# A change to a kernel

A Trainium2 kernel in Tile. Each change is traced through the code before it is run; then its result is given, and at the end why.

## The inputs

From the reference program:

~~~python
D_MODEL = 2048
BATCH = 1
SEQ = 256
DEPTH = 1
SSM_WIDTH = D_MODEL // 2
SSM_GROUP = 16
SSM_GROUPS = SSM_WIDTH // SSM_GROUP
SSM_STATE = 64
DT_MIN = 0.001
DT_MAX = 0.1
ATTN_HEADS = 8
HEAD_DIM = 128
ATTN_WIDTH = ATTN_HEADS * HEAD_DIM
MOBA_BLOCK = 256
MOBA_TOPK = 3
Q_BLOCK = 128
REL_BUCKETS = 32
REL_MAX_DIST = 128
D_FF = 4 * D_MODEL
N_MOD = 6
EPS = 1e-6
NEG_INF = -1e30
IN_WIDTH = SSM_WIDTH + 3 * ATTN_WIDTH + 2 * D_MODEL
kernel_name = "hybrid_s5_moba_gated_block"
_drawn_inputs = setup_inputs
def setup_inputs(seed: int = 0) -> dict:
    key = jax.random.key(seed)
    ks = jax.random.split(key, 24)
    f32 = jnp.float32
    nrm = lambda k, shape, s: jax.random.normal(k, shape, f32) * s
    n_idx = jnp.arange(SSM_STATE, dtype=f32)
    a_re = -0.5 + nrm(ks[4], (DEPTH, SSM_GROUPS, SSM_STATE), 0.01)
    a_im = math.pi * n_idx + nrm(ks[5], (DEPTH, SSM_GROUPS, SSM_STATE), 0.01)
    log_dt = jax.random.uniform(ks[6], (DEPTH, SSM_GROUPS), f32,
                                math.log(DT_MIN), math.log(DT_MAX))
    return {
        "x": nrm(ks[0], (BATCH, SEQ, D_MODEL), 1.0),
        "c": nrm(ks[1], (BATCH, D_MODEL), 1.0),
        "rel_bias": nrm(ks[2], (REL_BUCKETS, ATTN_HEADS), 0.5),
        "w_ada": nrm(ks[3], (DEPTH, D_MODEL, N_MOD * D_MODEL), 0.5 * D_MODEL ** -0.5),
        "b_ada": nrm(ks[7], (DEPTH, N_MOD * D_MODEL), 0.02),
        "norm_mix_g": 1.0 + nrm(ks[8], (DEPTH, D_MODEL), 0.02),
        "w_in": nrm(ks[9], (DEPTH, D_MODEL, IN_WIDTH), D_MODEL ** -0.5),
        "ssm_a_re": a_re,
        "ssm_a_im": a_im,
        "ssm_log_dt": log_dt,
        "ssm_b_re": nrm(ks[10], (DEPTH, SSM_GROUPS, SSM_STATE, SSM_GROUP), (2 * SSM_GROUP) ** -0.5),
        "ssm_b_im": nrm(ks[11], (DEPTH, SSM_GROUPS, SSM_STATE, SSM_GROUP), (2 * SSM_GROUP) ** -0.5),
        "ssm_c_re": nrm(ks[12], (DEPTH, SSM_GROUPS, SSM_GROUP, SSM_STATE), (2 * SSM_STATE) ** -0.5),
        "ssm_c_im": nrm(ks[13], (DEPTH, SSM_GROUPS, SSM_GROUP, SSM_STATE), (2 * SSM_STATE) ** -0.5),
        "ssm_d": nrm(ks[14], (DEPTH, SSM_WIDTH), 1.0),
        "w_glu": nrm(ks[15], (DEPTH, SSM_WIDTH, SSM_WIDTH), SSM_WIDTH ** -0.5),
        "b_glu": nrm(ks[16], (DEPTH, SSM_WIDTH), 0.02),
        "w_proj_ssm": nrm(ks[17], (DEPTH, SSM_WIDTH, D_MODEL), SSM_WIDTH ** -0.5),
        "w_proj_attn": nrm(ks[18], (DEPTH, ATTN_WIDTH, D_MODEL), ATTN_WIDTH ** -0.5),
        "w_out": nrm(ks[19], (DEPTH, D_MODEL, D_MODEL), D_MODEL ** -0.5),
        "norm_mlp_g": 1.0 + nrm(ks[20], (DEPTH, D_MODEL), 0.02),
        "w_ff1": nrm(ks[21], (DEPTH, D_MODEL, D_FF), D_MODEL ** -0.5),
        "w_ff2": nrm(ks[22], (DEPTH, D_FF, D_MODEL), D_FF ** -0.5),
        "norm_final_g": 1.0 + nrm(ks[23], (D_MODEL,), 0.02),
    }
def setup_inputs(seed=0):
    import zlib
    import numpy as np
    out = dict(_drawn_inputs(seed))
    spreads = {}
    factors = {'rel_bias': 3.412,
     'norm_mix_g': 8.0,
     'ssm_a_re': 64.0,
     'ssm_a_im': 64.0,
     'ssm_log_dt': 64.0,
     'ssm_b_re': 64.0,
     'ssm_b_im': 64.0,
     'ssm_c_re': 64.0,
     'ssm_c_im': 64.0,
     'w_glu': 2.732,
     'b_glu': 64.0,
     'norm_mlp_g': 6.184,
     'norm_final_g': 8.323}
    for name, (base, spread) in spreads.items():
        noise = np.random.default_rng([zlib.crc32(name.encode()), seed]).standard_normal(out[name].shape)
        drawn = base * np.exp(spread * noise) if base else spread * noise
        out[name] = __import__('jax').numpy.asarray(drawn.astype(out[name].dtype))
    for name, factor in factors.items():
        out[name] = (out[name] * factor).astype(out[name].dtype)
    return out
~~~

## The kernel

This version passes the check below. Parts that the changes do not touch are left out, as marked.

~~~python
import math
from contextlib import ExitStack, nullcontext
import numpy as np
import concourse.bacc as bacc
import concourse.bass as bass
import concourse.tile as tile
from concourse import mybir
from concourse.bass_utils import run_bass_kernel_spmd as _run
from concourse.masks import make_identity
F32 = mybir.dt.float32
F32R = mybir.dt.float32r
I32 = mybir.dt.int32
AF = mybir.ActivationFunctionType
OP = mybir.AluOpType
AX = mybir.AxisListType
P = 128
S = 256
D = 2048
KT = D // P
DFF = 8192
H = 8
EPS = 1e-6
NEG = -1e30
MAGIC = 12582912.0
LOG2E = 1.4426950408889634
LN2H = 0.693145751953125
LN2L = math.log(2.0) - LN2H
INV2PI = 1.0 / (2.0 * math.pi)
PI1 = 6.28125
PI2 = float(np.float32(np.round((2 * math.pi - PI1) * 2.0 ** 20) / 2.0 ** 20))
PI3 = 2 * math.pi - PI1 - PI2
SIN2PI = 2.0 * math.pi * (1.0 - 2.0 ** -21)
GELU_A = math.sqrt(0.044715)
GELU_B = math.sqrt(2.0 / math.pi)
VL = 383
OFF = 300
HOT = 4000
OF1 = 3000
SR1 = .27
# ... lines 40 to 57 stand in the diff
TW = 3
TF = 3
def _bucket_onehot():
    d = np.arange(256)
    nf = np.maximum(d, 1).astype(np.float32)
    large = 16 + (np.log(nf / np.float32(16)) / np.float32(math.log(8.0)) * np.float32(16)).astype(np.int32)
    b = np.where(d < 16, d, np.minimum(large, 31))
    oh = np.zeros((32, VL), np.float32)
    oh[b, 255 - d] = 1.0
    return oh
class Kern:
    def __init__(self, ctx, tc, a, out):
        self.tc, self.nc, self.a, self.out = tc, tc.nc, a, out
        e = ctx.enter_context
        self.cp = e(tc.tile_pool(name="cp", bufs=1))
        self.big = e(tc.tile_pool(name="big", bufs=1))
        self.wp = e(tc.tile_pool(name="wp", bufs=3))
        self.ps = e(tc.tile_pool(name="ps", bufs=1, space=bass.MemoryType.PSUM))
        self.dr = e(tc.tile_pool(name="dr", bufs=1, space=bass.MemoryType.DRAM))
        self.lanes = {}
# ... lines 78 to 89 stand in the diff
        return self.bank(name) if self.early else self.aux(name)
    def slot(self, tag, shape, dt=F32, name=None):
        return self.big.tile(shape, dt, name=name or tag, tag=tag, bufs=1)
    def after(self, ins=None):
        return self.tc.issue_after(ins.ins) if ins else nullcontext()
    def pin(self, ins):
        return self.tc.keep_in_program_order(ins)
    def idle(self, n):
        o = self.aux("unread")[:, 0:S]
        for _ in range(n):
            with self.after(self.adac):
                self.nc.tensor.matmul(o, self.whi[:, 0:P], self.whi[:, 0:S], start=True, stop=True)
    def lane(self, name, jobs, rate, credit=0.0):
        self.lanes[name] = [list(jobs), rate, credit]
    def pace(self, name, rate):
        self.lanes[name][1] = rate
    def step(self):
        for ln in self.lanes.values():
            ln[2] = min(ln[2] + ln[1], 3.0)
            while ln[0] and ln[2] >= 1.0:
                ln[2] -= 1.0
                ln[0].pop(0)()
    def flush(self, *names):
        for n in names or list(self.lanes):
            while self.lanes[n][0]:
                self.lanes[n][0].pop(0)()
    def load(self, src, kt, c0):
        w = self.wp.tile([P, 1024], F32, name="wraw", tag="wraw", bufs=7)
        if isinstance(kt, list):
            rows = src[kt[0] * P:(kt[0] + 2) * P, c0:c0 + 512].rearrange("(k p) c -> p k c", p=P)
            self.last = self.nc.sync.dma_start(w.rearrange("p (k c) -> p k c", k=2), rows)
        else:
            self.last = self.nc.sync.dma_start(w, src[kt * P:(kt + 1) * P, c0:c0 + 1024])
        return w
    def split(self, hi, lo, src):
        with self.after(self.hgate):
            h = self.nc.scalar.copy(hi, src)
        with self.after(self.gate):
            s = self.nc.vector.tensor_sub(lo, src, hi.bitcast(F32))
        self.done.append((s, h))
        return s
    def stream(self, src, kts, c0, homes=()):
        homes = list(homes)
        for kt in kts:
            with self.tc.high_priority(offset=OFF):
                w = self.load(src, kt, c0)
                if homes:
                    hi, lo = homes.pop(0)
                else:
                    hi = self.wp.tile([P, 1024], F32R, name="whi", tag="whi", bufs=4)
                    lo = self.wp.tile([P, 1024], F32R, name="wlo", tag="wlo", bufs=4)
                self.gate, self.hgate = self.gates.pop(0) if self.gates else (None, None)
                self.split(hi, lo, w)
                self.gate = self.hgate = None
            if not isinstance(kt, list):
                self.want(kt)
            yield kt, hi, lo
# ... lines 147 to 153 stand in the diff
            if i in mid:
                mid[i]()
            for blk in range(8):
                o = banks[blk // 2][:, (blk % 2) * S:(blk % 2 + 1) * S]
                c = slice(blk * P, (blk + 1) * P)
                st, sp = i == 0 and blk % 2 == 0, i == n - 1
                nc.tensor.matmul(o, hi[:, c], xh[:, kx, :], start=st, stop=False, skip_group_check=True)
                nc.tensor.matmul(o, hi[:, c], xl[:, kx, :], start=False, stop=False, skip_group_check=True)
                self.mm = nc.tensor.matmul(o, lo[:, c], xh[:, kx, :], start=False, stop=sp, skip_group_check=True)
                if blk == 3:
                    self.mid = self.mm
            self.whi = hi
# ... lines 166 to 172 stand in the diff
            for blk in range(4):
                for k, kt in enumerate(ks):
                    c = slice(512 * k + blk * P, 512 * k + (blk + 1) * P)
                    nc.tensor.matmul(banks[blk], hi[:, c], x2[:, :, kt, :], start=i + k == 0, stop=False,
                                     skip_group_check=True)
                    self.mm = nc.tensor.matmul(banks[blk][:, S:2 * S], lo[:, c], x2[:, 0, kt, :], start=False,
                                               stop=i == n - 1 and k == 1, skip_group_check=True)
# ... lines 180 to 186 stand in the diff
            u = (i,) + unit
            held.append(u)
            for t in range(2):
                if t and n - tail <= i < n - 1:
                    continue
                tk = slice(t * P, (t + 1) * P)
                for s in range(2):
                    o = banks[t * 2 + s]
                    c = slice(s * 512, (s + 1) * 512)
                    for q, kt, hi, lo in held if t else [u]:
                        kx = kt - koff
                        with self.after(prev if tail > 1 and i == n - 1 and t + s else None):
                            nc.tensor.matmul(o, xh[:, kx, tk], hi[:, c], start=q == 0, stop=False)
                            nc.tensor.matmul(o, xl[:, kx, tk], hi[:, c], start=False, stop=False)
                            self.mm = last = nc.tensor.matmul(o, xh[:, kx, tk], lo[:, c], start=False, stop=q == n - 1)
                    prev = last
                if t:
                    held = []
        return banks
    def ada_first(self, j, kt, done, home=None, gate=None):
        nc = self.nc
        n = 4 * (1 - j) + kt
        st = {}
        def load(i):
            if home is None:
                w = st[i] = self.wp.tile([P, 1024], F32, name="wraw", tag="wraw", bufs=7)
            else:
                w = st[i] = home[i]
            with self.after(self.last):
                ld = nc.sync.dma_start(w, self.a["wan"][j, kt, i])
            if self.early or home is not None:
                self.last = ld
        def total(i):
            w = st.pop(i).rearrange("p (k n) -> p k n", k=8)
            if i == 0:
                st["p"] = self.aux("adap")
            p = st["p"][:, 0:P]
            with self.after(None if self.early else gate):
                for k in range(8):
                    q = 32 * (k % 4)
                    m = nc.tensor.matmul(p[q:q + 32, :], self.cz[:, 8 * i + k, :], w[:, k, :], start=i == 0 and k < 4,
                                     stop=i == 1 and k > 3, tile_position=(0, q), skip_group_check=True)
            if i == 1:
                acc = self.s4[:, 512 + P * n:640 + P * n]
                self.acopy = nc.scalar.copy(acc, p)
                st["acc"], st["last"] = acc, m
        def fold(gate=None):
            pc = self.tmp("adac")
            with self.after(gate):
                self.adac = nc.tensor.matmul(pc[:, 0:1], st["acc"], self.ones[:, 0:1], start=True, stop=True)
            done(pc[:, 0:1])
        return ([(lambda i=i: load(i), lambda i=i: total(i)) for i in range(2)], fold, lambda: st["last"])
    def ada_job(self, vec, k0, n, done, ring=None):
        nc, v = self.nc, self.nc.vector
        pc = self.cp.tile([P, 2 * n], F32, name="pc", tag=f"pc{n}", bufs=3)
        st = {}
        def load(i):
            w = st[i] = ring.pop(0) if ring else self.wp.tile([P, 1024], F32, name="wraw", tag="wraw", bufs=7)
# ... lines 245 to 263 left out
            w = st[i] = self.wp.tile([P, 1024], F32, name="wraw", tag="wraw", bufs=7)
# ... lines 265 to 319 left out
    def ada_bcast(self, cols, dst, gate=None):
        p = self.aux("adab")
# ... lines 322 to 325 left out
        self.nc.scalar.copy(dst, p)
# ... lines 327 to 357 left out
    def load_x(self):
        self.x = self.slot("X16", [P, 2, D], name="x")
# ... lines 360 to 363 left out
    def rstd(self, ss, n, name):
# ... lines 365 to 368 left out
        nc.vector.tensor_scalar(v, ss, 1.0 / D, EPS, op0=OP.mult, op1=OP.add)
# ... lines 370 to 373 left out
        self.rs_last = nc.vector.scalar_tensor_tensor(s, t, 1.5, s, op0=OP.add, op1=OP.mult)
        return s
    def norm1(self):
        nc, v = self.nc, self.nc.vector
        x = self.x
        p = self.aux("ss")
# ... lines 380 to 387 left out
        v.tensor_scalar(w, p[:, 0:S], 1.0 / D, EPS, op0=OP.mult, op1=OP.add)
# ... lines 389 to 392 left out
        v.scalar_tensor_tensor(s, u, 1.5, s, op0=OP.add, op1=OP.mult)
# ... lines 394 to 397 left out
    def make_h1(self, k0, A, B, n=2):
# ... lines 399 to 404 left out
        self.split(self.ah[:, k0:k0 + n, :], self.al[:, k0:k0 + n, :], h[:, 0:n, :])
    def bias_prep(self):
# ... lines 407 to 413 left out
        p = self.aux("bv")
# ... lines 415 to 428 left out
    def bias_load(self):
# ... lines 430 to 432 left out
        for g in range(4):
            src = bass.AP(tensor=s.tensor, offset=s.offset + (P - 1 - 32 * g) * H,
                          ap=[[3 * P * H - H, 32], [1, S * H]])
            self.nc.gpsimd.dma_start(tz[32 * g:32 * g + 32], src)
    def exp_acc(self, x, name):
# ... lines 438 to 442 left out
        v.tensor_scalar(nn, xc, LOG2E, MAGIC, op0=OP.mult, op1=OP.add)
        v.tensor_scalar(nn, nn, MAGIC, None, op0=OP.subtract)
        v.scalar_tensor_tensor(r, nn, -LN2H, xc, op0=OP.mult, op1=OP.add)
        v.scalar_tensor_tensor(r, nn, -LN2L, r, op0=OP.mult, op1=OP.add)
        v.tensor_scalar(q, r, 1.0 / 5040, None, op0=OP.mult)
        for k in (720, 120, 24, 6, 2, 1):
            v.scalar_tensor_tensor(q, q, 1.0 / k, r, op0=OP.add, op1=OP.mult)
        v.tensor_scalar(n1, nn, 0.5, MAGIC, op0=OP.mult, op1=OP.add)
        v.tensor_scalar(n1, n1, MAGIC, None, op0=OP.subtract)
        v.tensor_sub(nn, nn, n1)
        for s, k in ((s1, n1), (s2, nn)):
            v.tensor_scalar(s, k, 127.0, MAGIC, op0=OP.add, op1=OP.add)
# ... lines 455 to 457 left out
    def ssm_params(self):
# ... lines 459 to 461 left out
        are, aim, ldt = par[:, 0:32], par[:, 32:64], par[:, 64:96]
        qq, s1, s2, _ = self.exp_acc(ldt, "dt")
        dt = tmp(0)
        v.scalar_tensor_tensor(dt, qq, 1.0, s1, op0=OP.add, op1=OP.mult)
# ... lines 466 to 472 left out
        v.scalar_tensor_tensor(mag, qq, 1.0, s1, op0=OP.add, op1=OP.mult)
# ... lines 474 to 476 left out
        v.scalar_tensor_tensor(em1, ss, -1.0, em1, op0=OP.add, op1=OP.add)
        n = tmp(5)
        r = tmp(6)
        v.tensor_scalar(n, th, INV2PI, MAGIC, op0=OP.mult, op1=OP.add)
        v.tensor_scalar(n, n, MAGIC, None, op0=OP.subtract)
        v.scalar_tensor_tensor(r, n, -PI1, th, op0=OP.mult, op1=OP.add)
        v.scalar_tensor_tensor(r, n, -PI2, r, op0=OP.mult, op1=OP.add)
        v.scalar_tensor_tensor(r, n, -PI3, r, op0=OP.mult, op1=OP.add)
# ... lines 485 to 487 left out
        v.tensor_scalar(n, self.g, MAGIC, MAGIC, op0=OP.add, op1=OP.subtract)
# ... lines 489 to 530 left out
    def ssm_load_bc(self):
        self.cmp = self.slot("S5", [P, 4, 32, 16], name="cmp")
# ... lines 533 to 537 left out
    def ssm_cc(self):
        self.drain(8)
# ... lines 540 to 566 left out
    def ssm_build1(self, part):
        c = self.cmp
        if part == 1:
            self.drain(5)
# ... lines 571 to 575 left out
        elif part < 3:
# ... lines 577 to 580 left out
    def ssm_build2(self, i, b):
        nc = self.nc
        self.VT = self.bp.rearrange("p i j s c -> p i j (s c)")
        p = self.aux("trv")
# ... lines 585 to 589 left out
        nc.scalar.copy(self.VT[:, i, 8 * b:8 * b + 8, :], p.rearrange("q (k n) -> q k n", n=64))
# ... lines 591 to 597 left out
    def ssm_build4(self):
# ... lines 599 to 604 left out
        def spread(b):
            nr = self.tt[:, b % 2].rearrange("p (i j s c) -> p i j s c", i=2, s=4, c=16)
            for i in range(2):
                nc.scalar.copy(nr[:, i], self.cmp[:, 2 + i, 8 * b:8 * b + 8, None, :].to_broadcast([P, 8, 4, 16]))
        def block(b):
            nr = self.tt[:, b % 2].rearrange("p (i j s c) -> p i j s c", i=2, s=4, c=16)
            js = slice(8 * b, 8 * b + 8)
            p = self.aux("rk")
# ... lines 613 to 620 left out
            for s in range(4):
                o = self.RT[:, js, 16 * s:64]
                v.scalar_tensor_tensor(o, pv[:, :, 0:64 - 16 * s], self.rmask[:, s:s + 1], o, op0=OP.mult, op1=OP.add)
# ... lines 624 to 636 left out
    def pairs(self, kts):
        return [kts[i:i + 2] for i in range(0, len(kts), 2)]
    def make_h(self, x, kts, A, B, gate=None, to=None):
        nc = self.nc
        self.h_lo = []
        ah, al = to or (self.ah, self.al)
        for ks in self.pairs(kts):
# ... lines 644 to 650 left out
            for k, kt in enumerate(ks):
                if B is None:
# ... lines 653 to 657 left out
            self.h_lo.append(self.split(ah[:, o, :], al[:, o, :], h[:, 0:len(ks), :]))
    def attn1(self, h):
        nc, v = self.nc, self.nc.vector
        s = self.asc[:, h % 2, 0:384]
        qT, kT = self.qk[:, 0, h, :], self.qk[:, 1, h, :]
        p = self.aux("sco")
# ... lines 664 to 666 left out
        v.scalar_tensor_tensor(s[:, 0:128], p[:, 0:128], scale, self.tz[:, 128:256, h], op0=OP.mult, op1=OP.add)
        v.scalar_tensor_tensor(s[:, 128:384], p[:, 128:384], scale, self.tz[:, :, h], op0=OP.mult, op1=OP.add)
# ... lines 669 to 676 left out
    def attn2(self, h):
        nc = self.nc
        s, pT = self.asc[:, h % 2, 0:384], self.asc[:, h % 2, 384:768]
        p2 = self.aux("ptr")
        for i in range(3):
            nc.tensor.transpose(p2[:, i * P:(i + 1) * P], s[:, i * P:(i + 1) * P], self.ident)
        nc.scalar.copy(pT, p2[:, 0:384])
    def attn3(self, h):
        nc = self.nc
        pT = self.asc[:, h % 2, 384:768]
        p3 = self.aux("pav")
# ... lines 688 to 691 left out
        nc.scalar.copy(self.yatt[:, h, :], p3[:, 0:S])
# ... lines 693 to 711 left out
    def hop_in(self):
        self.U2 = self.slot("S4", [P, 4, 512], name="u2")
        self.hop(False, self.nc.gpsimd)
    def hop_out(self):
        self.yT = self.slot("S3", [P, 4, 8, 64], name="yT")
        self.hop(True, self.nc.gpsimd)
    def ssm_start(self):
        self.rw = self.slot("SV", [P, 4, 512], name="rw")
        self.sri = self.slot("S3", [P, 2, 2, 512], name="sri")
# ... lines 721 to 734 left out
    def ssm_in(self, b, tabs):
# ... lines 736 to 739 left out
        pr, pi = self.aux("vr"), self.aux("vi")
# ... lines 741 to 755 left out
    def ssm_scan(self, b):
# ... lines 757 to 760 left out
        for w in (wr, wi):
            v.tensor_tensor_scan(w, dk, w, 0.0, op0=OP.mult, op1=OP.add)
# ... lines 763 to 771 left out
    def ssm_ys(self, b):
        nc = self.nc
        p = self.aux("ys")
# ... lines 775 to 785 left out
        nc.scalar.copy(self.U2[:, b, :], p)
    def ssm_gelu(self):
        nc, v = self.nc, self.nc.vector
        for h in range(4):
# ... lines 790 to 793 left out
            v.scalar_tensor_tensor(t, t, 1.0, y, op0=OP.add, op1=OP.mult)
# ... lines 795 to 797 left out
    def body(self):
        nc, a, v = self.nc, self.a, self.nc.vector
        with self.hot():
            self.s4 = self.slot("S4", [P, 2048], name="s4")
# ... lines 802 to 809 left out
            x = self.x = self.slot("X16", [P, KT, S], name="xt")
            for i in range(4):
                nc.sync.dma_start(x[:, 4 * i:4 * i + 4, :], a["xt"][:, 4 * i:4 * i + 4, :])
            self.cz = self.tz0[:, 1536:2048].rearrange("p (k m) -> p k m", k=KT)
# ... lines 814 to 822 left out
        A1, B1 = self.col("A1", KT), self.col("B1", KT)
        A2, B2 = self.col("A2", KT), self.col("B2", KT)
        def fin_scale(vec, A, g, k0, n):
            s = slice(k0, k0 + n)
            def f(acc):
                v.tensor_add(A[:, s], acc, self.bada[vec][:, s])
                v.scalar_tensor_tensor(A[:, s], A[:, s], 1.0, g()[:, s], op0=OP.add, op1=OP.mult)
# ... lines 830 to 851 left out
        win = a["w_in"][0]
        with self.tc.high_priority(offset=OF1):
            self.norm1()
            a2 = self.slot("A2", [P, 2, KT, S], F32R, name="ah")
            self.ah, self.al = a2[:, 0], a2[:, 1]
            parts0 = modn(0)
            for units, fold, last in parts0:
                for ld, tot in units:
                    ld()
            totals(parts0)
            self.scale1(0, n=1)
            self.make_h1(0, A1, B1, 1)
            self.gates = [(None, self.acopy)]
            for i in range(4):
                self.ada_bcast(rc[:, 4 * i:4 * i + 4], self.cb[:, i * 512:(i + 1) * 512])
            self.ssm_params()
        hv, hq = [self.slot(n, [P, 4, 1024], name="ahm") for n in ("VT", "QT")]
        h4 = [self.slot(n, [P, 2, 1024], name="ahs") for n in ("RT", "S5")]
        regs = [h[:, i, :] for h in (hv, hq) for i in range(4)]
        homes = {1: regs[0:4], 2: regs[4:8], 3: [h[:, i, :] for h in h4 for i in range(2)]}
        def follow(kt):
            def f():
                with self.tc.high_priority(offset=OF1):
                    parts = modn(kt, homes[kt], (self.mid, self.mm))
                    for units, fold, last in parts:
                        for ld, tot in units:
                            ld()
                    self.scale1(kt, n=1)
                    totals(parts)
                    self.idle(8)
                    self.make_h1(kt, A1, B1, 1)
                    self.gates = [(None, self.acopy)] + ([(None, self.done[-1][1])] * 3 if kt == 3 else [])
            return f
        self.early = False
        self.qk = self.slot("S1", [P, 2, 8, S], name="qk")
        self.v = self.slot("SV", [P, 2, 1024], name="v")
        self.uT = self.slot("S3", [P, 4, 8, 64], name="uT")
        def qk_evac(i, banks, add):
            for b in range(4):
                d = self.qk[:, i, 2 * b:2 * b + 2, :]
                src = banks[b].rearrange("p (k s) -> p k s", s=S)
                if add:
                    v.tensor_add(d, d, src)
                else:
                    nc.scalar.copy(d, src)
        def v_evac(banks, add):
            for b in range(4):
                d = self.v[:, b // 2, (b % 2) * 512:(b % 2 + 1) * 512]
                if add:
                    v.tensor_add(d, d, banks[b])
                else:
                    nc.scalar.copy(d, banks[b])
        def u_evac(banks, add):
            for b in range(4):
                d = self.uT[:, :, 2 * b:2 * b + 2, :]
                src = banks[b].rearrange("p (k c s) -> p s k c", k=2, s=4)
                if add:
                    v.tensor_add(d, d, src)
                else:
# ... lines 911 to 927 stand in the diff
            v.tensor_add(s, acc, self.bada[vec][:, 4 * ch:4 * ch + 4])
            return s
        def fin_g1(ch):
            def f(acc):
                g1t[ch] = gcol(2, ch, acc)
            return f
        def g1_row(ch):
            while ch not in g1t:
                self.lanes["ada"][0].pop(0)()
            if ch == 0:
                g1t["t"] = self.slot("S4", [P, D], name="g1b")
# ... lines 939 to 945 stand in the diff
            elif which == 2:
# ... lines 947 to 952 stand in the diff
        def hjob(k0):
            def f():
                self.make_h1(k0, A1, B1)
                ready.append(k0)
                if k0 == 8:
                    self.lanes["ada"][1] = R2
                if k0 == 14:
                    self.lanes["ada"][1] = R3
                    self.lanes["ssm"][1] = SR2
            return f
        def want(kt):
            while kt // 2 >= len(ready):
                self.lanes["ada"][0].pop(0)()
        self.want = want
        nop = lambda: None
        units = []
        wide = [h[:, 2 * i:2 * i + 2, :].rearrange("p k c -> p (k c)") for h in (hv, hq) for i in range(2)]
        ring = wide * 3 + wide[2:4] * 6
        for k0 in range(4, KT, 2):
            units += mod1(k0, 2, ring) + [(None, hjob(k0))]
        free = {None: range(4)}
        free.update({i: (i + 4,) for i in range(8)})
        free.update({i: (i + 2,) for i in range(10, 22)})
        def drain(n):
# ... lines 977 to 988 stand in the diff
                self.lanes["ssm"][1] = SR1
        self.want = lambda kt: None
        self.hop_in()
        self.flush("ssm")
        self.lanes["ada"][1] = R4
        self.bias_load()
# ... lines 995 to 1002 stand in the diff
            self.ssm_start()
            tabs[0] = self.ssm_table(0)
        def scan(b):
            self.ssm_scan(b)
        bgl = []
        for b in range(4):
            bgl += [lambda b=b: self.ssm_in(b, tabs), lambda b=b: scan(b)]
            if b:
                bgl.append(lambda b=b: self.ssm_ys(b - 1))
        bgl.append(lambda: self.ssm_ys(3))
        bgl.append(self.ssm_gelu)
        bgl.append(self.hop_out)
        self.lane("m", self.attn_jobs() + [start], RAT, 1.0)
        self.lanes["ada"][1] = RS0
        def to_ssm():
# ... lines 1018 to 1038 stand in the diff
            self.split(yh[:, 2 * k:2 * k + 2], yl[:, 2 * k:2 * k + 2], self.yatt[:, 2 * k:2 * k + 2])
        def proj_attn(cg):
            banks = self.gemm_t(a["w_proj_attn"][0], range(8), cg * 1024, yh, yl)
            for b in range(4):
                d = gb[:, cg * 8 + 2 * b:cg * 8 + 2 * b + 2, :].rearrange("p k s -> p (k s)")
                v.tensor_mul(d, d, banks[b])
        proj_attn(0)
        self.lanes["ada"][1] = RPA
        yy = self.slot("VT", [P, 2, 8, S], F32R, name="yy")
        yT = self.yT.rearrange("p s k c -> p k s c")
        sc4 = lambda z: z.rearrange("p k (s c) -> p k s c", s=4)
        self.gate, self.hgate = self.done[-4]
        for k in range(4):
            self.split(sc4(yy[:, 0, 2 * k:2 * k + 2]), sc4(yy[:, 1, 2 * k:2 * k + 2]), yT[:, 2 * k:2 * k + 2])
        self.gate = self.hgate = None
        banks = self.gemm_t(a["w_glu"][0], range(8), 0, yy[:, 0], yy[:, 1])
        gg = self.slot("QT", [P, 2, 8, S], F32R, name="gg")
        sg = self.slot("S5", [P, 4, 2, S], name="sg")
        for b in range(4):
            t = sg[:, b]
            for k in range(2):
                nc.scalar.activation(t[:, k], banks[b][:, k * S:(k + 1) * S], AF.Sigmoid,
                                     bias=self.bglu[:, 2 * b + k:2 * b + k + 1])
            s = slice(2 * b, 2 * b + 2)
            v.tensor_mul(sc4(t), sc4(t), yT[:, s])
            self.split(gg[:, 0, s], gg[:, 1, s], t)
        proj_attn(1)
        m2 = self.slot("A2", [P, 2, KT, S], F32R, name="mh")
        mh, ml = m2[:, 0], m2[:, 1]
        for cg in range(2):
# ... lines 1069 to 1075 stand in the diff
                self.split(mh[:, s], ml[:, s], d)
        self.lane("x", self.load_x(), .25, -.5)
        self.lane("g1", [lambda ch=ch: g1_row(ch) for ch in range(4)], .25)
        self.lanes["ada"][1] = RWO
        x1 = self.x
        xs = self.slot("S1", [P, 2, D], name="xs")
        sq = self.col("sq", 8)
        for cg in range(2):
            if cg:
                self.pin(nc.scalar.activation(self.col("dum1", 1), self.eps, AF.Sqrt))
                hp = self.slot("T", [P, 2, 4, S], F32R, name="hp")
                self.lane("hp", [lambda k0=k0: self.make_h(x1, range(k0, k0 + 2), A2, None, self.mm, (hp[:, 0], hp[:, 1]))
                                 for k0 in (0, 2)], .25)
                self.lane("pace", [lambda: self.pace("ada", .8)] + [nop] * 9 + [lambda: self.pace("ada", .2)], 1.0)
            banks = self.gemm_n(a["w_out"][0], range(KT), cg * 1024, mh, ml, tail=TW if cg else 1)
            self.flush("x", "g1")
            if cg:
                self.flush("hp")
            with self.hot():
                for b in range(4):
                    t, c = b // 2, slice(cg * 1024 + (b % 2) * 512, cg * 1024 + (b % 2) * 512 + 512)
                    tmp = xs[:, t, c]
                    self.pin(v.tensor_mul(tmp, banks[b], g1t["t"][:, c]))
                    self.pin(v.tensor_add(x1[:, t, c], x1[:, t, c], tmp))
                    nc.scalar.activation(tmp, x1[:, t, c], AF.Square,
                                         accum_out=sq[:, t * 4 + cg * 2 + b % 2:t * 4 + cg * 2 + b % 2 + 1])
        def scale2(c, act, gate):
            for t in range(2):
                o, i_ = xs[:, t, c * 512:(c + 1) * 512], x1[:, t, c * 512:(c + 1) * 512]
                if t and act:
                    nc.scalar.activation(o, i_, AF.Copy, scale=rs2[:, t:t + 1])
                else:
                    with self.after(gate):
                        last = v.tensor_scalar(o, i_, rs2[:, t:t + 1], None, op0=OP.mult)
            return last
        with self.hot():
            ss2 = self.col("ss2", 2)
            self.pin(v.reduce_sum(ss2, sq.rearrange("p (t c) -> p t c", t=2), axis=AX.X))
            rs2 = self.rstd(ss2, 2, "r2")
            a2 = self.slot("A2", [P, 2, KT, S], F32R, name="h2h")
            self.ah, self.al = a2[:, 0], a2[:, 1]
            s0 = scale2(0, 0, None)
            s1 = scale2(1, 0, s0)
        self.gates = [(None, None)] * 4 + [(s1, self.sq_last)] * 2
        self.agate = s1
        b2r = self.slot("RT", [P, 512], name="b2r")
        wb = self.col("wb", 8)
        hs = {}
        def h_first():
            with self.hot():
                self.make_h(xs, range(0, 4), A2, B2, self.mm)
                hs["h0"] = self.h_lo[-1]
        def h_second():
            with self.hot():
                p = self.aux("rrow")
                for t in range(2):
                    with self.after(self.mm):
                        nc.tensor.matmul(p[:, t * P:(t + 1) * P], rs2[:, t:t + 1].to_broadcast([P, P]), self.ident,
                                         start=True, stop=True)
                nc.scalar.copy(self.R, p[:, 0:S])
# ... lines 1136 to 1138 left out
        g2b = self.slot("S3", [P, D], name="g2b")
# ... lines 1140 to 1150 left out
        def square(g, f, t, b):
            last = self.done[-1][1]
            for k in range(2):
# ... lines 1154 to 1156 left out
                if q is not None:
# ... lines 1158 to 1162 left out
        self.lane("act", [], 1.0)
        def ff1(g, k0=0, part=None):
            f = self.slot(("VT", "QT")[(1 - g if g < 2 else g) % 2], [P, 2, 8, S], F32R, name="ff")
            ffs[g] = f
            t = part if part is not None else self.slot(("T", "SV")[g % 2], [P, 4, 512], name="fr")
            for h in range(2):
                banks = self.gemm_d(w1, range(k0, KT), g * 1024 + 512 * h, a2)
                for b in range(4):
                    q = t[:, 2 * h + b // 2, (b % 2) * S:(b % 2 + 1) * S]
                    if part is not None:
                        v.tensor_add(q, q, banks[b][:, 0:S])
                        v.tensor_add(q, q, banks[b][:, S:2 * S])
                    else:
                        nc.scalar.copy(q, banks[b][:, S:2 * S])
                        v.tensor_add(q, q, banks[b][:, 0:S])
                self.flush("act")
                self.lane("act", [nop, nop] + [lambda b=b: square(g, f, t, b) for b in (2 * h, 2 * h + 1)], 1.0)
# ... lines 1180 to 1191 left out
                        v.scalar_tensor_tensor(o, o, rf, gfb[:, cc], op0=OP.mult, op1=OP.mult)
                    nc.sync.dma_start(self.out[0, t * P:(t + 1) * P, cc], o)
        def ff2(g):
            if g == 7:
                self.flush("act")
            f = ffs.pop(g)
            for cg in range(2):
                banks = self.gemm_n(w2, range(8 * g, 8 * g + 8), cg * 1024, f[:, 0], f[:, 1], koff=8 * g,
                                    tail=TF if g == 7 and cg else 1)
                for b in range(4):
                    t, c = b // 2, slice(cg * 1024 + (b % 2) * 512, cg * 1024 + (b % 2) * 512 + 512)
                    d = acc[:, t, c]
                    if g == 1:
                        nc.scalar.copy(d, banks[b])
                    elif g < 7:
                        v.tensor_add(d, d, banks[b])
                        if g == 6:
                            v.tensor_mul(d, d, g2b[:, c])
                            v.tensor_add(x1[:, t, c], x1[:, t, c], d)
                    else:
                        with self.hot():
                            v.tensor_mul(d, banks[b], g2b[:, c])
                            v.tensor_add(x1[:, t, c], x1[:, t, c], d)
                            nc.scalar.activation(d, x1[:, t, c], AF.Square,
                                                 accum_out=fq[:, t * 4 + cg * 2 + b % 2:t * 4 + cg * 2 + b % 2 + 1])
                        if cg == 0:
                            v.tensor_mul(x1[:, t, c], x1[:, t, c], gfb[:, c])
                        elif b % 2:
                            final(t)
        parts = []
        self.lanes["ada"][1] = 0.0
        for g in range(NP):
            part = self.slot(("S4", "T", "SV", "S5")[g], [P, 4, 512], name="part")
            if g:
                banks = self.gemm_t(w1, range(0, 8), g * 1024, self.ah, self.al)
            else:
                wh, wl = [self.slot(n, [P, 4, 1024], F32R, name="wf") for n in ("VT", "QT")]
                banks = self.gemm_t(w1, range(0, 4), 0, hp[:, 0], hp[:, 1], mid={2: h_first, 3: h_second},
                                    homes=[(wh[:, k, :], wl[:, k, :]) for k in range(4)])
            for b in range(4):
                if g:
                    nc.scalar.copy(part[:, b, :], banks[b])
                else:
                    with self.after(hs["h0"]):
                        v.tensor_mul(part[:, b, :].rearrange("p (k s) -> p k s", s=S),
                                     banks[b].rearrange("p (k s) -> p k s", s=S),
                                     self.R[:, None, :].to_broadcast([P, 2, S]))
            parts.append(part)
            if g == 0:
                self.lanes["ada"][1] = RM
                self.agate = None
            if g == 1:
                scale2(2, 0, self.done[-1][0])
                scale2(3, 0, self.done[-1][0])
                self.ada_bcast(B2[:, 0:4], b2r, self.mm)
        self.flush()
        self.lane("shift", self.ahead(self.shift_job(b2r, wb)), .34)
        for c in (2, 3):
# ... lines 1250 to 1255 stand in the diff
            else:
                ff1(g)
            if i == 0:
                continue
            if i == 1:
                acc = self.slot("S1", [P, 2, D], name="y2")
            if g == 3:
                gfb = self.slot("S5", [P, D], name="gfb")
                nc.gpsimd.dma_start(gfb, a["norm_final_g"].rearrange("(o d) -> o d", o=1).to_broadcast([P, D]))
            if g == 6:
                self.flush()
            ff2((1, 0, 2, 3, 4, 5, 6)[i - 1])
        with self.after(self.done[-1][1]):
            nc.scalar.activation(self.col("dum2", 1), self.eps, AF.Sqrt)
        ff2(7)
_INS = ["x", "c", "rel_bias", "w_in", "w_glu", "w_proj_ssm", "w_proj_attn", "w_out", "w_ff1", "w_ff2", "norm_final_g"]
def _layouts(i):
    f = lambda n: np.asarray(i[n])[0]
    cols = [f("norm_mix_g").reshape(16, P), f("norm_mlp_g").reshape(16, P), f("b_glu").reshape(8, P),
            f("b_ada").reshape(96, P)]
    rep2 = lambda z: np.repeat(z.reshape(32, 2), 64, axis=1)
    d = np.broadcast_to(f("ssm_d").reshape(32, 2, 1, 16), (32, 2, 4, 16)).reshape(32, P)
    spar = [f("ssm_a_re").reshape(32, P), f("ssm_a_im").reshape(32, P), rep2(f("ssm_log_dt")), d]
    b = [f("ssm_b_" + s).reshape(32, 2, 64, 16).transpose(1, 2, 0, 3).reshape(P, 32, 16) for s in ("re", "im")]
    c = [f("ssm_c_" + s).reshape(32, 2, 16, 64).transpose(1, 3, 0, 2).reshape(P, 32, 16) for s in ("re", "im")]
    return {"xt": f("x").T.reshape(KT, P, S).transpose(1, 0, 2), "wat": f("w_ada").T,
            "cols": np.concatenate(cols).T, "spar": np.concatenate(spar).T,
            "ccol": f("c").reshape(KT, P).T,
            "wan": np.stack([f("w_ada")[:, j * D:j * D + 512].reshape(2, 8, P, 4, P).transpose(3, 0, 2, 1, 4)
                             .reshape(4, 2, P, 1024) for j in (0, 1)]),
            "w1t": f("w_ff1")[0:512, 0:1024].T.reshape(4, 2, P, 512).transpose(0, 2, 1, 3).reshape(4, P, 1024),
            "bt": np.stack(b, 1), "ct": np.stack(c, 1)}
def kernel(**inputs):
    nc = bacc.Bacc("TRN2", target_bir_lowering=False, num_devices=1, dynamic_dma_scratch_size=4096)
    arrays, aps = {}, {}
    host = {n: np.ascontiguousarray(inputs[n]) for n in _INS}
    host.update({n: np.ascontiguousarray(z) for n, z in _layouts(inputs).items()})
    host["onehot"] = _bucket_onehot()
    for name, arr in host.items():
        arrays[f"in_{name}_dram"] = arr
        aps[name] = nc.dram_tensor(f"in_{name}_dram", arr.shape, mybir.dt.from_np(arr.dtype),
                                   kind="ExternalInput").ap()
    out = nc.dram_tensor("out_0_dram", (1, S, D), F32, kind="ExternalOutput").ap()
    with tile.TileContext(nc, schedule_with_timeline_sim=True) as tc, ExitStack() as ctx:
        Kern(ctx, tc, aps, out).body()
    r = _run(nc, [arrays], core_ids=[0])
    return r.results[0]["out_0_dram"]
~~~

## The check

Each version is built for the chip and then run in the instruction-level simulator with its race detector on. The run must end, and the outputs must be finite and agree with the reference within bounds. A version can fail by a data race, a semaphore race, a deadlock, NaN or inf, wrong values, a read of memory that it has not written, or a refusal by the build. The simulator fills memory that was never written with NaN and refuses most reads of bytes that still belong to an earlier tile. Tile gives a tile its slot at its first write; tiles of one tag take their slots in the order in which the code first writes them, while other ready work may be reordered; a deadlock over slots is found when the kernel is built.

## Change 1, to the kernel above

~~~diff
--- before.py
+++ after.py
@@ -40,18 +40,19 @@
 SR2 = 1.4
 SC = 1.0
 NS = 2
-SL = 18
-R1 = .92
+SL = 21
+R1 = .76
 R2 = .56
 R3 = .0
 R4 = .5
 RS0 = .6
 RS1 = .3
 RS2 = .3
+RS3 = .7
 GR = (4, 6, 6)
 RAT = 1.5
 RSS = .43
-RPA = .95
+RPA = .75
 RWO = .6
 RM = 1.05
 NP = 4
@@ -78,12 +79,20 @@
         self.early = True
         self.last = self.gate = self.hgate = self.agate = None
         self.gates = []
+        self.turn = None
         self.done = []
         self.want = lambda kt: None
     def hot(self):
         return self.tc.high_priority(offset=HOT)
     def bank(self, name):
         return self.ps.tile([P, 512], F32, name=name, tag="mm", bufs=5)
+    def four(self, name):
+        if self.turn is None:
+            return [self.bank(f"{name}{b}") for b in range(4)]
+        self.turn = not self.turn
+        if self.turn:
+            return [self.bank(f"{name}{b}") for b in range(4)]
+        return [self.bank(f"{name}0")] + [self.aux(f"{name}{b}") for b in range(1, 4)]
     def aux(self, name):
         return self.ps.tile([P, 512], F32, name=name, tag="ax", bufs=3)
     def tmp(self, name):
@@ -147,7 +156,7 @@
             self.step()
     def gemm_t(self, src, kts, c0, xh, xl, koff=0, mid={}, homes=()):
         nc = self.nc
-        banks = [self.bank(f"pt{b}") for b in range(4)]
+        banks = self.four("pt")
         n = len(kts)
         for i, (kt, hi, lo) in enumerate(self.stream(src, kts, c0, homes)):
             kx = kt - koff
@@ -166,7 +175,7 @@
         return banks
     def gemm_d(self, src, kts, c0, x2):
         nc = self.nc
-        banks = [self.bank(f"pd{b}") for b in range(4)]
+        banks = self.four("pd")
         pairs = self.pairs(list(kts))
         n = len(pairs)
         for i, (ks, hi, lo) in enumerate(self.stream(src, pairs, c0)):
@@ -180,7 +189,7 @@
         return banks
     def gemm_n(self, src, kts, c0, xh, xl, koff=0, tail=1):
         nc = self.nc
-        banks = [self.bank(f"pn{b}") for b in range(4)]
+        banks = self.four("pn")
         n = len(kts)
         held, prev = [], None
         for i, unit in enumerate(self.stream(src, kts, c0)):
@@ -911,17 +920,24 @@
                     nc.scalar.copy(d, src)
         gpart = {}
         def g_evac(banks, add):
-            if add:
-                self.ga = self.slot("X16", [P, KT, S], name="ga")
-            else:
+            if not add:
                 gpart["p"] = self.slot("S4", [P, 8, S], name="gp")
             for b in range(4):
                 s = slice(2 * b, 2 * b + 2)
                 src = banks[b].rearrange("p (k s) -> p k s", s=S)
                 if add:
-                    v.tensor_add(self.ga[:, s, :], gpart["p"][:, s, :], src)
+                    v.tensor_add(self.ga[:, 8 + 2 * b:10 + 2 * b, :], gpart["p"][:, s, :], src)
                 else:
                     nc.scalar.copy(gpart["p"][:, s, :], src)
+        def g2_evac(banks, add):
+            self.drain(4)
+            for b in range(4):
+                d = self.ga[:, 2 * b:2 * b + 2, :]
+                src = banks[b].rearrange("p (k s) -> p k s", s=S)
+                if add:
+                    v.tensor_add(d, d, src)
+                else:
+                    nc.scalar.copy(d, src)
         g1t = {}
         def gcol(vec, ch, acc):
             s = self.cp.tile([P, 4], F32, name="gc", tag=f"gc{ch}", bufs=1)
@@ -939,7 +955,7 @@
             self.ada_bcast(g1t[ch], g1t["t"][:, ch * 512:(ch + 1) * 512])
         late = self.ahead(mod2(0) + sum([self.ada_job(2, 4 * ch, 4, fin_g1(ch)) for ch in range(4)], [])
                           + mod2(1) + mod2(2) + mod2(3))
-        def qkvu(which, g0, g1):
+        def qkvu(which, g0, g1, mid={}):
             kts = range(groups[g0][0], sum(groups[g1]))
             if which < 2:
                 qk_evac(which, self.gemm_t(win, kts, 1024 + 1024 * which, self.ah, self.al), g0)
@@ -947,6 +963,8 @@
                 v_evac(self.gemm_n(win, kts, 3072, self.ah, self.al), g0)
             elif which == 4:
                 g_evac(self.gemm_t(win, kts, 4096, self.ah, self.al), g0)
+            elif which == 5:
+                g2_evac(self.gemm_t(win, kts, 5120, self.ah, self.al, mid=mid), g0)
             else:
                 u_evac(self.gemm_t(win, kts, 0, self.ah, self.al), g0)
         ready = [0, 2]
@@ -977,12 +995,13 @@
             while len(ready) < n:
                 self.lanes["ada"][0].pop(0)()
         self.drain = drain
+        self.ga = self.x
         self.lane("second", [follow(kt) for kt in (1, 2, 3)], 1.0)
         self.lane("xr", [nop] * 3 + [lambda k0=k0: self.scale1(k0, self.done[-1][0]) for k0 in range(4, KT, 2)], .5)
         jobs = self.ringed(units, free)
         self.lane("ada", [nop] * 3 + jobs[0:1] + [nop] * 2 + jobs[1:] + late, R1)
         self.lane("ssm", [nop] * SL + self.ssm_builds(), 1.0)
-        for u in ((0, 0, 0), (1, 0, 0), (2, 0, 0), (3, 0, 0), (4, 0, 1), (3, 1, 1), (2, 1, 1), (1, 1, 1), (0, 1, 2),
+        for u in ((0, 0, 0), (1, 0, 0), (2, 0, 0), (3, 0, 0), (5, 0, 0), (4, 0, 1), (3, 1, 1), (2, 1, 1), (1, 1, 1), (0, 1, 2),
                   (4, 2, 2), (3, 2, 2)):
             qkvu(*u)
             if u == (4, 0, 1):
@@ -995,8 +1014,8 @@
         qkvu(1, 2, 2)
         qkvu(2, 2, 2)
         ga = self.ga
-        self.asc = ga[:, 8:14, :].rearrange("p k s -> p (k s)").rearrange("p (i n) -> p i n", i=2)
-        self.yatt = self.slot("S5", [P, 8, S], name="yatt")
+        self.asc = self.gb0 = None; self.asc=self.slot("S5",[P,2,768],name="asc")
+        self.yatt = self.slot("S4", [P, 8, S], name="yatt")
         gb = self.slot("S1", [P, KT, S], name="gb")
         tabs = {}
         def start():
@@ -1018,21 +1037,21 @@
             self.flush("m")
             self.lane("m", bgl, RSS)
             self.lanes["ada"][1] = RS1
-        for i in range(1, 4):
-            if i == 3:
+        qkvu(5, 1, 2, {8: to_ssm})
+        for i in range(2):
+            if i:
                 self.lanes["ada"][1] = RS2
-            dst, c0 = ((ga, 4096), (ga, 5120), (gb, 6144), (gb, 7168))[i]
-            banks = self.gemm_t(win, range(KT), c0, self.ah, self.al, mid={8: to_ssm} if i == 1 else {})
+            banks = self.gemm_t(win, range(KT), 6144 + 1024 * i, self.ah, self.al)
             for b in range(4):
-                nc.scalar.copy(dst[:, (i % 2) * 8 + 2 * b:(i % 2) * 8 + 2 * b + 2, :],
+                nc.scalar.copy(gb[:, i * 8 + 2 * b:i * 8 + 2 * b + 2, :],
                                banks[b].rearrange("p (k s) -> p k s", s=S))
         self.flush("m")
-        self.lanes["ada"][1] = RS2
+        self.lanes["ada"][1] = RS3
         def sig(t, q):
             d = t[:, 4 * q:4 * q + 4, :].rearrange("p k s -> p (k s)")
             with self.after(self.done[-1][1]):
                 nc.scalar.activation(d, d, AF.Sigmoid)
-        self.lane("sig", [lambda t=t, q=q: sig(t, q) for t in (gb, ga) for q in range(4)], 1.0)
+        self.lane("sig", [lambda t=t, q=q: sig(t, q) for t, q in [(gb, q) for q in range(4)] + [(ga, q) for q in (2, 3, 0, 1)]], 1.0)
         yh = self.slot("SV", [P, 8, S], F32R, name="yh")
         yl = self.slot("T", [P, 8, S], F32R, name="yl")
         for k in range(4):
@@ -1069,7 +1088,7 @@
             banks = self.gemm_t(a["w_proj_ssm"][0], range(8), cg * 1024, gg[:, 0], gg[:, 1])
             for b in range(4):
                 s = slice(cg * 8 + 2 * b, cg * 8 + 2 * b + 2)
-                d = ga[:, s, :]
+                d = ga[:, 8 - 8 * cg + 2 * b:10 - 8 * cg + 2 * b, :]
                 dk = d.rearrange("p k (c s) -> p k s c", s=4)
                 v.tensor_mul(dk, dk, banks[b].rearrange("p (k s c) -> p k s c", k=2, s=4))
                 v.tensor_add(d, d, gb[:, s, :])
@@ -1250,6 +1269,7 @@
             self.make_h(xs, range(4 * c, 4 * c + 4), A2, B2)
         self.lane("ada", late2, 0.3)
         acc = None
+        self.turn = False
         for i, g in enumerate((1, 0, 2, 3, 4, 5, 6, 7)):
             if g < NP:
                 ff1(g, 8 if g else 4, parts[g])
~~~

### Trace

1. Hunks in order.
- Constants: `SL` 18→21, `R1` .92→.76, `RPA` .95→.75, new `RS3`; lane pacing only.
- `self.turn = None` in `__init__`.
- New `four`: four PSUM banks, from tag "mm" (bufs 5), or one "mm" plus three "ax" (bufs 3).
- `gemm_t`, `gemm_d`, `gemm_n` take their banks from `four`.
- `g_evac`: no new "ga" tile in tag X16; the sum goes to `self.ga[:, 8:16]`. New `g2_evac` writes `self.ga[:, 0:8]`.
- `qkvu` gains `mid` and `which == 5` (columns 5120:6144).
- `self.ga = self.x`; unit `(5, 0, 0)` inserted before `(4, 0, 1)`.
- `asc` moves from `ga[:, 8:14]` to its own tile in tag S5; `yatt` moves from S5 to S4.
- `qkvu(5, 1, 2, {8: to_ssm})` replaces the 5120 pass; the gb loop runs twice; the sigmoid order on ga becomes 2, 3, 0, 1.
- proj_ssm reads ga with the halves swapped.
- `self.turn = False` before the MLP loop.

2. Gate arithmetic. With `GR = (4, 6, 6)` the groups read as (0,4), (4,6), (10,6); the line defining `groups` is left out. `(5,0,0)` covers kt 0..3 with add=0 and copies. `(5,1,2)` covers kt 4..15 with add=1 and adds. That is 12 steps, so `mid` key 8 fires. Columns 5120: land in ga[0:8] and columns 4096: in ga[8:16]. For cg=0, b=0, d is ga[8:10], the 4096 gate, as the old ga[0:2] was. For cg=1, b=3, d is ga[6:8], the last pair of the 5120 gate. The indices agree. For gb, i=0 gives 6144 into rows 0:8 and i=1 gives 7168 into rows 8:16, unchanged.

3. Does `g2_evac` overwrite x too early? `self.ga` is the xt tile, [P,16,S], fully written by four DMAs. The first `g2_evac` overwrites x[:, 0:8]. Tile orders by traced access, so every reader of x[0:8] must be traced before it.
- `norm1` is traced before.
- `scale1(k0, …)` runs in lane "xr": 3 nops and 6 jobs at rate .5. `step()` appears to run once per kt after the `yield`; five units of 4 kt give 20 steps, credit 10, and 9 items need 18. The lane is empty by step 18, before the evacuation.
- `make_h1(k0)` for k0=4, 6 is covered by `self.drain(4)`: `ready = [0, 2]` grows to four entries only after hjob(4) and hjob(6) have run.
Whichever of the two reads x, rows 0:8 are read first. `drain(4)` closes it.

4. Does hjob run ahead of its `scale1`? In "xr", scale1(4) is item 4 (step 8), scale1(6) step 10, and so on to scale1(14) at step 18. "ada" is slower than before (.76): hjob(4) comes at step 15, after scale1(4), and `drain(4)` forces hjob(6) only at step 20. The next call that can force is `want(kt)` in `(4,0,1)`, after step 20. All six scale1 jobs precede these two calls.

5. x[8:16] is overwritten at `(4,2,2)`. Its gemm streams kt 10..15 through `want(kt)`; kt=15 needs `len(ready) > 7`, so hjob(14) is traced already. The write `ga[8+2b:10+2b] = gpart + src` follows every reader. gpart (S4) is written at `(4,0,1)` as before. The later tenant of X16, `load_x`, is written by lane "x" after proj_ssm has finished with ga; one fewer tile passes through that tag.

6. Tag S5, bufs=1. Order of tenants: ahs (home), `cmp`, now `asc`, then `sg`, part 3, `gfb`. `cmp` belongs to the ssm builds, and `self.flush("ssm")` precedes the creation of `asc`. `asc` is 1536 fp32, under the 2048 of `ahs`, so no growth. Reads of `asc` cover 0:384 written in `attn1` and 384:768 written by `nc.scalar.copy(pT, …)`. Is a stale byte read? In `attn1` both `s[:, 0:128]` and `s[:, 128:384]` are written before use. `sg` comes after `to_ssm` has flushed the attention lane.

7. Tag S4, bufs=1. Tenants by creation: s4, gp, `U2` (`hop_in`), `yatt`, `g1b`, part 0. `hop_in` runs before `yatt` exists: `self.U2 = self.slot("S4", [P, 4, 512], name="u2")` and at once `self.hop(False, self.nc.gpsimd)`. The body of `hop` is left out. U2 is also written in print by `ssm_ys`: `nc.scalar.copy(self.U2[:, b, :], p)`, and `hop_out` ends `bgl`.

8. Lifetimes in that one slot.
- `yatt` is first written by `attn3`, `nc.scalar.copy(self.yatt[:, h, :], …)`, in lane "m" before `to_ssm`.
- `yatt` is last read by `self.split(yh…, yl…, self.yatt…)`, traced after the final `self.flush("m")`.
- U2 is accessed by `ssm_ys(0..3)` in `bgl`, which `to_ssm` installs after flushing all attention jobs and `start`.
The two tiles are live together in trace order; before the change `yatt` sat in S5 and U2 had S4 alone. Can the scheduler serialise them?

9. Case A: U2 gets the slot first, at `hop_in`. Then `yatt` waits for U2's release, which needs ssm_in, scan, ys and the later U2 accesses. `ssm_start` allocates `rw` in tag "SV" and `ssm_in`/`ssm_scan` work from it. SV is held by `self.v`, the attention values. The readers of `self.v` are the matmuls of `attn3` into `p3 = self.aux("pav")`, eight heads. Each p3 is released only after its copy into `yatt`, which is blocked. Tag "ax" has 3 slots, so at most three pav tiles can be written; heads 3..7 never read v, and "ptr", "sco", "vr", "vi" and "ys" get no bank either. So v is not released, `rw` gets no slot, U2 never finishes, and `yatt` never gets S4. This is a cycle: yatt → U2 → ssm jobs → ax and SV slots → attn3 copies → yatt.

10. Case B: U2's first write is `ssm_ys(0)`, after `yatt`. Then U2 waits for `yatt`'s release at the split into `yh` (tag SV) and `yl` (tag T). `yh` is written after `rw` in tag order and needs `rw` released, after scan(3). `ssm_ys(0)`, (1), (2) each hold an "ys" aux bank whose copy to U2 is blocked. `ssm_in(2)` comes after ys(0) and `ssm_in(3)` after ys(0) and ys(1): two banks are held and it needs two, "vr" and "vi", of three. If both are live together the cycle closes here too; those lines are left out. An allocation directly followed by `hop` points to case A.

11. `four` in the MLP loop. `turn` False → True on the first call: four "mm" banks; the next call takes one "mm" and three "ax". Total PSUM stays 5+3 = 8 banks. Any lane job traced inside such a gemm that needs `aux` waits for the evacuation. That holds only if the gemm does not depend on the job; lanes "shift" and `late2` are left out, so this stays an open, later risk. Start flags are per bank and unchanged.

12. Weighing. The x aliasing and the index swap are consistent, closed by `drain(4)` and `want`. The S4 move puts `yatt` and U2 in one single-buffer tag with overlapping lifetimes, and the chain through SV and the three "ax" banks prevents either order. A slot deadlock is found at build, ahead of any numeric fault or race in the run. The forecast is a deadlock.

Verdict before the run: it deadlocks (chance of passing: 7 in 100).

### Result

The version deadlocked.

~~~text
DeadlockException: Deadlock detected!
Tile rw_3951 (needed by I-4090, InstTensorTensor from kernel.py::757) is waiting for a slot of tag 'SV' of pool 'big' (bufs=1); all of that tag's slots are held by v_315.
Tile tbl_3953 (needed by I-3955, InstTensorTensor from kernel.py::735) is waiting for a slot of tag 'T' of pool 'big' (bufs=1); all of that tag's slots are held by tz_3180.
Tile yatt_3507 (needed by I-3610, InstTensorCopy from kernel.py::701) is waiting for a slot of tag 'S4' of pool 'big' (bufs=1); all of that tag's slots are held by u2_3147.
Tile sco_3755 (needed by I-3756, InstMatmult from kernel.py::673) is waiting for a slot of tag 'ax' of pool 'ps' (bufs=3); all of that tag's slots are held by pav_3607, pav_3692, pav_3751.
Tile gb_3508 (needed by I-4850, InstTensorCopy from kernel.py::1046) is waiting for a slot of tag 'S1' of pool 'big' (bufs=1); all of that tag's slots are held by qk_314.
Tile pt1_4855 (needed by I-4870, InstMatmult from kernel.py::169) is waiting for a slot of tag 'mm' of pool 'ps' (bufs=5); all of that tag's slots are held by pt0_4134, pt0_4854, pt1_4135, pt2_4136, pt3_4137.
Tile whi_5038 (needed by I-5040, InstTensorCopy from kernel.py::135) is waiting for a slot of tag 'whi' (without tag= or offset=, a tile's tag is its name) of pool 'wp' (bufs=4); all of that tag's slots are held by whi_4860, whi_4937, whi_4967, whi_4997.
Tile wraw_5289 (needed by I-5290, InstDMACopy from kernel.py::131) is waiting for a slot of tag 'wraw' (without tag= or offset=, a tile's tag is its name) of pool 'wp' (bufs=7); all of that tag's slots are held by wraw_5025, wraw_5036, wraw_5066, wraw_5146, wraw_5176, wraw_5206, wraw_5259.
If the tiles on a line above must be live at the same time, raise bufs= for their tag or give some of them another tag.
  line 1319, in kernel: with tile.TileContext(nc, schedule_with_timeline_sim=True) as tc, ExitStack() as ctx:
~~~

## Trying a fix

Steps 7 to 9 (case A) found it: `yatt_3507` waits for S4, held by `u2_3147`; `pav_3607`, `pav_3692` and `pav_3751` fill "ax"; `rw_3951` waits for SV, held by `v_315`. `yatt` must leave S4. S5 fits it once `asc` moves to S3, likely idle from `hop_in` to `ssm_start`.

~~~diff
--- before.py
+++ after.py
@@ -1015,6 +1015,6 @@
         qkvu(2, 2, 2)
         ga = self.ga
-        self.asc = self.gb0 = None; self.asc=self.slot("S5",[P,2,768],name="asc")
-        self.yatt = self.slot("S4", [P, 8, S], name="yatt")
+        self.asc = self.slot("S3", [P, 2, 768], name="asc")
+        self.yatt = self.slot("S5", [P, 8, S], name="yatt")
         gb = self.slot("S1", [P, KT, S], name="gb")
         tabs = {}
~~~

`yatt` gets S5 after `cmp` and leaves before `sg`, so the attention copies no longer wait for U2. `asc` needs 1536 of the 2048 fp32 in S3, follows `uT`, and ends with the last `attn3`, ahead of `sri`; no slot grows. The left-out `hop` is likely the last reader of `uT`. The remaining risk is `four`: its three "ax" banks in the MLP could block a lane job and reveal a second deadlock. A pass is more likely. Chance of passing: 79 in 100.

The patched version passed the check.

The run confirms that the build finds slots for every tile and that the outputs agree in the simulator; the patched version was not run on a chip. The patch cures the fault. It gives up `yatt` in S4 and `asc` in S5, and adds waits: `asc` for `uT`, `sri` for `asc`. That S3 is idle there was a guess at the left-out `hop`. A tag of its own for `yatt` should also break the cycle, given room; that was not run.

## Why change 1 failed

The rule comes from the check's description and the message: a bufs=1 tag holds one tile from its first write to its last access, so tiles that must be live together need separate tags or more bufs. Before the change, `yatt` sat in S5 and `asc` inside `ga`, so U2 had S4 alone over that span. In the patched version `start` follows the attention jobs in lane "m", which puts `asc` ahead of `sri` in S3.

On a chip. The build stops while the instructions are being ordered, so no program exists and nothing reaches a chip.

The trace in hindsight. Steps 8 and 9 decided it and hold, with case A as the order met.

Step 7 and the choice of case A in step 10 rested on the left-out `hop`; the holder that the message names settles it. Case B was not run, and step 10 left it open whether it closes a cycle, so the claim in step 12 that the chain prevents either order goes further than was shown. Step 9 omitted the parallel waits of `tbl` on `tz` and `gb` on `qk`.

Steps 2 to 4 rested on left-out `groups`, `scale1` and `make_h1`, and step 11 left the risk of `four` open. The patched version differs only in the two slot lines, so it passes with all of that in place, `self.turn = False` included. That agrees with those steps in the simulator, though no run tested any of these hunks alone.

To carry over. When a tile moves to another bufs=1 tag, list that tag's tenants with the first write and last access of each, and check whether the current holder's release depends, through other tags or PSUM slots, on work that needs the moved tile, and whether the moved tile's own release depends in the same way on the tenant after it.
